# A change to a kernel

A Trainium2 kernel in raw Bass. Each change is traced through the code before it is run; then its result is given, and at the end why.

## The inputs

From the reference program:

~~~python
D_MODEL = 1024
BATCH = 1
SEQ = 512
DEPTH = 1
MEM_LEN = 256
HG_HEADS = 4
HG_KEY_DIM = 128
HG_VAL_DIM = 128
HG_KW = HG_HEADS * HG_KEY_DIM
HG_VW = HG_HEADS * HG_VAL_DIM
HG_CHUNK = 64
ATT_Q_HEADS = 8
ATT_KV_HEADS = 2
ATT_GROUP = ATT_Q_HEADS // ATT_KV_HEADS
ATT_HEAD_DIM = 64
ATT_QW = ATT_Q_HEADS * ATT_HEAD_DIM
ATT_KVW = ATT_KV_HEADS * ATT_HEAD_DIM
WINDOW = 128
ATT_BLOCK = 128
ROPE_THETA = 500000.0
ROT_DIM = ATT_HEAD_DIM // 4
MEM_HEADS = 4
MEM_HEAD_DIM = D_MODEL // MEM_HEADS
D_FF = 2816
CONV_WIDTH = 3
NORM_EPS = 1e-6
IN_SPLITS = (HG_KW, HG_KW, HG_KW, HG_VW, HG_VW, ATT_QW, ATT_KVW, ATT_KVW, D_MODEL, D_MODEL)
IN_COLS = sum(IN_SPLITS)
SPLIT_IDX = [int(c) for c in np.cumsum(IN_SPLITS)[:-1]]
CHUNK = 64
Q_BLOCK = 128
EPS = 1e-6
MLA_HEADS = 8
MLA_NOPE = 64
MLA_ROPE = 32
MLA_V = 64
MLA_Q_RANK = 384
MLA_KV_RANK = 256
ROPE_BASE = 10000.0
MLA_WIDTH = MLA_HEADS * MLA_V
DSA_HEADS = 8
DSA_HEAD_DIM = 64
DSA_WIDTH = DSA_HEADS * DSA_HEAD_DIM
def setup_inputs(seed=0):
    out = dict(first_inputs(seed))
    for name, value in second_inputs(seed + 1).items():
        if name != "x":
            out[name + "_2"] = value
    return out
def setup_inputs(seed=0):
    import zlib
    import numpy as np
    out = dict(_drawn_inputs(seed))
    spreads = {}
    factors = {'norm_mix': 4.625,
     'lower_bounds': 3.299,
     'hg_norm': 6.87,
     'attn_sink': 8.0,
     'norm_mem': 8.0,
     'norm_mem_kv': 8.0,
     'norm_ffn': 3.68,
     'conv_b': 8.0,
     'final_norm': 2.766,
     'norm_g_2': 4.432,
     'g_q_lat_2': 8.0,
     'g_kv_lat_2': 8.0}
    for name, (base, spread) in spreads.items():
        noise = np.random.default_rng([zlib.crc32(name.encode()), seed]).standard_normal(out[name].shape)
        drawn = base * np.exp(spread * noise) if base else spread * noise
        out[name] = __import__('jax').numpy.asarray(drawn.astype(out[name].dtype))
    for name, factor in factors.items():
        out[name] = (out[name] * factor).astype(out[name].dtype)
    return out
~~~

## The kernel

This version passes the check below. Parts that the changes do not touch are left out, as marked.

~~~python
from contextlib import ExitStack
import numpy as np
import concourse.bass as bass
from concourse import mybir
F32, F32R, I32 = mybir.dt.float32, mybir.dt.float32r, mybir.dt.int32
ACT = mybir.ActivationFunctionType
ALU = mybir.AluOpType
AX = mybir.AxisListType
P = 128
S = 512
ST = S // P
D = 1024
# ... lines 13 to 29 left out
RUN = 32
# ... lines 31 to 38 left out
IDXW_SCALE = IDX_HEADS ** -0.5
# ... lines 40 to 59 left out
MEM_ORDER = [("k", 0, 0), ("k", 0, 1), ("q", 0, 0), ("q", 0, 1)] + [m for step in MEM_STEPS for m in step]
# ... lines 61 to 75 left out
for _name, _need in STREAM:
    FIRST[_name] = len(ENDS)
    for _k in _need:
        _slots += _k
        ENDS.append(_slots)
FULL, REST = divmod(_slots, RAW)
SLOTS = (FULL + (REST > 0)) * RAW
def running(table):
    at, n = {}, 0
    for name, count in table:
        at[name] = n
        n += count
# ... lines 88 to 92 left out
SPLIT, _ = running([("mix", DC), ("rec", 4), ("att", 4), ("merged", DC), ("memory", DC), ("mem", DC),
                    ("mem_out", DC), ("ffn", DC), ("hidden", FC), ("mix2", DC), ("q_lat", 3),
                    ("c_kv", 2), ("y_a", 4), ("y_b", 4), ("merged2", DC)])
IN_BANKS = {SPLIT[n] + c for n in ("mix", "merged", "memory", "mem", "ffn", "hidden", "mix2", "q_lat", "merged2")
            for c in range({"hidden": FC, "q_lat": 3}.get(n, DC))}
NORMS = ["mix", "memory", "mem", "ffn", "final", "mix2", "q_lat", "c_kv", "out"]
CHUNKS = {n: {"q_lat": 3, "c_kv": 2}.get(n, DC) for n in NORMS}
SQUARE, _ = running([(n, CHUNKS[n]) for n in NORMS[1:]])
ADDED, _ = running([(n, CHUNKS[n] - 1) for n in NORMS[1:]])
TURNED, _ = running([(f"head{h}", 1) for h in range(HG_HEADS)] + [("v_a", 1)] + [(f"mem{h}", 2) for h in range(MEM_HEADS)]
                    + [("v_b", 4)])
SILU, _ = running([("q_r", 4), ("g_r", 4), ("z_a", 4), ("z_b", 4)])
HALF_DONE, _ = running([("rec_mix", DC // 2), ("att_mix", DC // 2), ("uq", 3), ("ukv_k", 3), ("ukv_v", 3),
                        ("a_mix", DC // 2), ("b_mix", DC // 2)])
ROTATE, _ = running([("first", 5), ("second", 3)])
# ... lines 108 to 110 left out
    return 0, i + 1
KINDS = {
    "window": dict(heads=[0, 4, 1, 5, 2, 6, 3, 7], keys=band, per_round=8, banks=1, out="att", group=2),
    "memory": dict(heads=list(range(MEM_HEADS)), keys=lambda i: (0, 2), per_round=4, banks=2, out="mem_out", group=1),
    "mla": dict(heads=list(range(8)), keys=causal, per_round=8, banks=1, out="y_a", group=2),
    "dsa": dict(heads=list(range(8)), keys=causal, per_round=8, banks=1, out="y_b", group=2),
}
KINDS["window"]["serves"] = [(1, slice(0, S)), (0, slice(0, 2 * P)), (2, slice(P, S)), (3, slice(2 * P, S))]
# ... lines 119 to 132 stand in the diff
    n = range(a // size, (b - 1) // size + 1)
    return [(items[i], max(a - size * i, 0), min(b - size * i, size)) for i in n]
VALUE_STEPS = [[("v_b", 0)], [("v_b", 1)], [("v_b", 2), ("v_b", 3)], [("v_b", 4), ("v_b", 5)], [("v_b", 6)], [("v_b", 7)]]
def dsa_pieces(s):
    if s < 8:
        return pieces(6 * s, 6 * s + 6, DSA_ITEMS[2:8], BLK)
    whole = [(item, 0, BLK) for item in VALUE_STEPS[s - 8]] if s < 14 else []
    return whole + (pieces(4 * (s - 12), 4 * (s - 11), DSA_ITEMS[16:18], BLK) if s >= 12 else [])
def dsa_done(s):
    return [item for item, a, b in dsa_pieces(s) if b == BLK]
def mix_pieces(s):
    out = []
    for n in range(16 + 72 * s // 16, 16 + 72 * (s + 1) // 16):
        p, w = divmod(n, 24)
        k, i = (4 * p + w // 8, w % 8) if w < 16 else (4 * p + 2 + (w - 16) // 4, w % 4)
        out.append((k, i))
# ... lines 149 to 153 left out
NORM_LAG = 1
# ... lines 155 to 165 left out
def build(nc, stream, xT, memT, pos, vecs, ident_d, const_r, const_a, const_d, sink_d, relb_d, gvec, x1_d, out_d):
    with ExitStack() as ctx:
# ... lines 168 to 174 left out
        def place(name, shape, dt=F32, at=None):
            size = 4 * int(np.prod(shape[1:]))
            off = aligned(size) if at is None else at
            assert off + size <= 229344, (name, off + size)
            if at is None:
                top[0] = off + size
            return nc.alloc_sbuf_tensor_at(name, shape, dt, offset=off)
# ... lines 182 to 189 left out
        ident = place("ident", [P, P])
# ... lines 191 to 194 left out
        sums0 = aligned()
        sums = place("sums", [P, S])
        std = place("std", [P, S])
        rstd0 = aligned()
        rstd = place("rstd", [P, S])
        nt0 = aligned()
        nt = place("nt", [P, 2, S])
# ... lines 202 to 208 stand in the diff
        ocol = place("ocol", [P, 16])
        tick = place("tick", [P, 2])
        warm = place("warm", [P, len(NORMS) + 2])
        g12 = place("g12", [P, DC])
        OVER = top[0] = aligned()
        cA = place("cA", [P, COLS_A])
        cR = place("cR", [P, COLS_R], F32R)
# ... lines 216 to 279 left out
        u0 = aligned()
# ... lines 281 to 283 left out
        uH = place("uH", [P, DC, S], F32R, at=u0)
        uL = place("uL", [P, 5, S], F32R, at=u0 + 4 * 8 * S)
        eps = place("eps", [P, P], at=u0 + 4 * 13 * S)
# ... lines 287 to 342 left out
        def bank(b):
            return pair[b // 2][:, S * (b % 2):S * (b % 2) + S]
# ... lines 345 to 391 left out
        a_sc, a_max, a_neg, a_exp, a_prob, a_turn, a_pt, a_pv = (
# ... lines 393 to 443 left out
        def _(pe):
            mm = nc.tensor.matmul
# ... lines 446 to 452 left out
            def norm_sum(name, width=S):
# ... lines 454 to 456 left out
                mm(bank(7)[:, :width], ones[:, :], sums[:, :width], start=True, stop=True).then_inc(sum_done, 1)
# ... lines 458 to 470 left out
            def weight(r, j):
                cs = slice(P * j, P * j + P)
# ... lines 473 to 475 left out
            def project_two(stage, xs, inputs):
                g = FIRST[stage]
                outs, slots = [open_bank(g), open_bank(g + 1)], []
                order = [(0, 0), (0, 1), (1, 0), (1, 1)] + [(n, k) for k in range(2, len(xs)) for n in range(2)]
# ... lines 480 to 501 left out
            def turn_chunk(stage, raw, at, k, tiles=ST):
                out_of_bank(pe, FIRST[stage] + raw)
                out = open_bank(FIRST[stage] + at)
                for t in range(tiles):
                    cs = slice(P * t, P * t + P)
# ... lines 507 to 527 left out
            def rotate(name, n, src, raw, perm, at=None, to=None):
# ... lines 529 to 536 left out
                mm(out, perm, src, start=True, stop=True).then_inc(rot_done, 1)
# ... lines 538 to 556 left out
            def token_scales(heads):
                for h in heads:
                    pe.wait_ge(o_diag, h + 1)
                    mm(bank((5, 6, 7, 4)[h]), ones[:, :], kk[:, 1, h, :], start=True, stop=True).then_inc(o_wide, 1)
            def recurrence(beside):
# ... lines 562 to 564 left out
                def turn_logs(h):
# ... lines 566 to 568 left out
                    for d in range(2):
                        for i in range(ST):
                            cs = slice(P * i, P * i + P)
# ... lines 572 to 589 left out
                def tile_decays(h, i):
# ... lines 591 to 594 left out
                    for d, name in enumerate(("Df", "Db")):
                        for x, low in ((lftH, False), (lftL, True)):
                            for g in range(2):
                                rows = slice(HALF * g, HALF * g + HALF)
                                last = mm(bank(2 + 2 * d + g)[:, :LQ], x[rows, d, i, :], c_r(name, 0, LQ)[rows, :],
                                          start=not low, stop=low)
                    last.then_inc(dec_done, 1)
                def tile_scores(h, i):
# ... lines 603 to 608 left out
                    for l in range(1, LEVELS):
                        xs = slice(P * (l - 1), P * l)
                        mm(pair[3][:, P * l:P * l + P], X[:, n % 2, 1, xs], X[:, n % 2, 0, xs], start=True, stop=True)
                    cs = slice(P * i, P * i + P)
                    if i == 0:
                        pe.wait_ge(k_made, h + 1)
                    mm(pair[3][:, :P], xk[:, cs], xq[:, cs], start=True, stop=True)
                    mm(pair[3][:, P * LEVELS:], kfb[:, cs], qT[:, h, cs], start=True, stop=True).then_inc(sc_done, 1)
                def cross_scores(h):
# ... lines 618 to 624 left out
                    for j in range(ST):
# ... lines 626 to 628 left out
                        mm(out[:, P * t:P * t + P], e[:, near_k[j]:near_k[j] + P], e[:, near_q[t]:near_q[t] + P], start=True, stop=True)
                        f = 2 if j < 2 else 0
                        at, step = far_q[f]
                        last = mm(out[:, P * f:P * f + 2 * P].rearrange("p (t k) -> p t k", t=2), e[:, far_k[j]:far_k[j] + P],
                                  e[:, at:at + 2 * step].rearrange("p (t k) -> p t k", t=2)[:, :, :P], start=True, stop=True)
                    last.then_inc(cross_done, 1)
                def output(h):
# ... lines 636 to 641 left out
                    for j in range(ST):
                        last = mm(bank(2), vr[:, j, P * h:P * h + P], Sg[:, j, :], start=j == 0, stop=j == ST - 1)
# ... lines 644 to 648 left out
                for n in range(2):
                    pe.wait_ge(spreads, n + 1)
                    mm(bank(6 + n), c_a("pick", 0, P), wide[:, n, :], start=True, stop=True).then_inc(widened, 1)
# ... lines 652 to 654 left out
                beside(0, 0)
                for h in range(HG_HEADS):
# ... lines 657 to 660 left out
                    beside(h, 1)
                    tile_decays(h, 2)
                    tile_scores(h, 1)
                    if more:
                        beside(h, 2)
# ... lines 666 to 673 left out
                    else:
                        beside(h, 3 if more else 2)
# ... lines 676 to 680 left out
                    if not more:
                        beside(h, 3)
                    if more:
                        tile_decays(h + 1, 0)
                    beside(h, 4)
                    if more:
                        beside(h + 1, 0)
                    output(h)
            def attention(name, terms, value, probs, turned, beside=lambda s: None, tail=lambda n: None):
                kind = KINDS[name]
                units, u0, n, group = kind["units"], kind["first"], len(kind["units"]), kind["group"]
# ... lines 692 to 719 stand in the diff
                    pe.wait_ge(a_pt, u0 + ST * (js[-1] + 1))
                    ahead = 2 if banks == 1 else 1
                    if ST * js[0] % per == 0 and rnd >= ahead:
                        pe.wait_ge(nt_made, k0 + banks * (rnd - ahead + 1))
                    for bk in range(banks):
                        out = bank(6 + (rnd % 2 if banks == 1 else bk))
                        for n_t, (t, qs) in enumerate(kind["serves"]):
                            for j in js:
                                w, rows = value(kind["heads"][j], t, bk)
# ... lines 729 to 746 stand in the diff
                g = FIRST[stage] + k
                if i == 0:
                    open_bank(g)
                    if half <= 0:
                        open_slot()
                r = (n_slot[0] - 1) % SPL
                x, n = (n_parts[i], DC) if gate else (branch[i], 4)
# ... lines 754 to 759 left out
            def project_part(stage, c, xs, a, b):
# ... lines 761 to 765 left out
                for k in range(a, b):
                    last = three(bank(g % 2), weight(r, k), xs[k], k == 0, k == len(xs) - 1)
                if b == len(xs):
                    last.then_inc(multiplied, 1)
            def head_rows(h):
                return slice(64 * (h % 2), 64 * (h % 2) + 64)
            n_parts = parts(nH, nL, DC)
            pe.wait_ge(ones_set, 2)
            for p in range(DC // 2):
                pe.wait_ge(mix_added, p + 1)
                for i in range(ST):
                    last = mm(bank(7)[:, i:i + 1], mix_sq[:, 2 * p, P * i:P * i + P], ones[:, 0:1],
# ... lines 778 to 781 left out
            for i in range(ST):
                last = mm(bank(6)[:, P * i:P * i + P], ocol[:, i:i + 1].broadcast_to([P, P]), ident[:, :], start=True, stop=True)
# ... lines 784 to 789 left out
            def head_beside(h, j):
# ... lines 791 to 794 left out
                elif h + 1 == HG_HEADS:
                    if j == 1:
                        project("k_a", 0, 1, n_parts)
                    if j < 2:
                        for c in (2 * j, 2 * j + 1):
                            rotate("first", c, qa[:, c, :], FIRST["q_a"] + c, c_a("perm", 0, P), q_turn(c))
                    elif j == 2:
                        project("v_a", 0, 1, n_parts)
                    elif j == 3:
                        turn_chunk("v_a", 0, 1, TURNED["v_a"])
                        rotate("first", 4, ka[:, :], FIRST["k_a"], c_a("perm", 0, P), FIRST["k_turn"])
# ... lines 806 to 818 left out
            def window_terms(h, i, keys):
                rows = slice(64 * (h // 4), 64 * (h // 4) + 64)
                return [(qa[rows, h % 4, P * i:P * i + P], ka[rows, keys])]
            def window_value(h, t, bk):
                rows = slice(64 * (h // 4), 64 * (h // 4) + 64)
# ... lines 824 to 829 left out
            attention("window", window_terms, window_value, wx, wPT, rec_beside,
# ... lines 831 to 834 left out
            norm_sum("memory", MEM)
# ... lines 836 to 845 left out
            pe.wait_ge(nl_made, SPLIT["memory"] + DC)
# ... lines 847 to 871 left out
            mm(bank(6), eps[:, :], sums[:, :], start=False, stop=True).then_inc(sum_done, 1)
            project("q_lat", 1, 2, u_parts)
            project("c_kv", 0, 2, u_parts)
            def relative_bias(a, b):
                rows = slice(0, REL_BUCKETS)
                mm(bank(7)[0:8, :b - a], relb[:, :], c_d("onehot", a, b)[rows, :], start=True, stop=True).then_inc(gv_done, 1)
# ... lines 878 to 886 left out
            for i in range(ST):
                cs = slice(P * i, P * i + P)
                last = nc.tensor.transpose(bank(4)[:, cs], pk[:, cs], ident[:, :])
            last.then_inc(rep_done, 1)
            mm(bank(2), c_d("rep_k", 0, P), pk[:, :], start=True, stop=True).then_inc(rep_done, 1)
            mm(bank(3), c_d("rep_r", 0, P), pk[:, :], start=True, stop=True).then_inc(rep_done, 1)
# ... lines 893 to 998 left out
        def _(act):
# ... lines 1000 to 1005 left out
            def product(stage, c):
                g = FIRST[stage] + c
                per = {"uq": 2, "ukv_k": 4, "ukv_v": 4}.get(stage)
                if per is not None and c % per < per - 1:
                    act.wait_ge(half_done, HALF_DONE[stage] + c // per * (per - 1) + c % per + 1)
# ... lines 1011 to 1013 left out
            def copy_out(stage, c, dst, cols=None, scale=1.0):
                b, free = product(stage, c)
                A(dst, b if cols is None else cols(b), ACT.Copy, scale=scale).then_inc(free, 1)
# ... lines 1017 to 1026 left out
            def deviation(name, width=S):
# ... lines 1028 to 1031 left out
                A(std[:, :width], bank(7)[:, :width], ACT.Sqrt, scale=1.0 / (P * CHUNKS[name]), bias=EPS).then_inc(std_made, 1)
# ... lines 1033 to 1046 left out
            def high(name, c, dst, width=S):
                k = SPLIT[name] + c
                act.wait_ge(nt_made, k + 1)
                A(dst, split_at(k, width), ACT.Copy).then_inc(nh_made, 1)
# ... lines 1051 to 1060 left out
            def head_out(h, j):
                stage = f"head{h}"
                if j < 2:
                    b, free = product(stage, j)
                    A(kk[:, j, h, :], b, ACT.Sigmoid).then_inc(free, 1)
# ... lines 1066 to 1074 left out
            def recurrence(beside):
# ... lines 1076 to 1079 left out
                def logs_high(h):
                    act.wait_ge(lf_turned, h + 1)
                    A(lftH[:, :, :, :].rearrange("p d t k -> p (d t k)"), pair[1][:, :], ACT.Copy).then_inc(lh_made, 1)
# ... lines 1083 to 1091 left out
                def cross_copies(h):
# ... lines 1093 to 1095 left out
                    for j in range(ST):
                        for a, b in ((0, P * j), (P * j + P, S)):
                            if b > a:
                                last = A(Sg[:, j, a:b], bank(2 + (j + 1) % ST)[:, a:b], ACT.Copy)
# ... lines 1100 to 1111 left out
                A(sinA[:, :], bank(6), ACT.Copy).then_inc(tables, 1)
# ... lines 1113 to 1115 left out
                beside(0, 0)
                for h in range(HG_HEADS):
# ... lines 1118 to 1120 left out
                    beside(h, 1)
# ... lines 1122 to 1125 left out
                    beside(h, 2)
# ... lines 1127 to 1129 left out
                    beside(h, 3)
                    if more:
                        decays(n + UNITS + 1, LQ)
                    beside(h, 4)
                    if more:
                        beside(h + 1, 0)
                    if not more:
                        act.wait_ge(o_sum, 1)
                        A(ocol[:, 0:4 * h], bank(3)[:, 0:4 * h], ACT.Sqrt, scale=1.0 / P, bias=EPS).then_inc(o_std, 1)
                    act.wait_ge(o_done, h + 1)
                    A(kk[:, 0, h, :], bank(2), ACT.Square).then_inc(o_sq, 1)
                    A(qT[:, h, :], bank(2), ACT.Copy).then_inc(o_out, 1)
            def last_deviation():
                act.wait_ge(o_sum, 2)
                A(ocol[:, 12:16], bank(4)[:, 0:4], ACT.Sqrt, scale=1.0 / P, bias=EPS).then_inc(o_std, 1)
            def attention(name, probs, turned, dst, sink=False, beside=lambda s: None, tail=lambda n: None):
                kind = KINDS[name]
                units, u0, n, group = kind["units"], kind["first"], len(kind["units"]), kind["group"]
                per, banks = kind["per_round"], kind["banks"]
                turn_lag, _, out_lag = kind["lags"]
# ... lines 1150 to 1182 stand in the diff
            def mix_out(stage, k, sg, before=None):
                if k % 4 < 2:
                    c, ring = 2 * (k // 4) + k % 4, sg.shape[1]
                    y = 4 * (c // 2) + 2 + c % 2
                    if c >= ring:
                        out_of_bank(act, FIRST[stage] + y - 2 * ring)
                    elif before is not None:
                        out_of_bank(act, FIRST[before] + y + 2 * (DC - ring))
                    bk, free = product(stage, k)
                    A(sg[:, c % ring, :], bk, ACT.Sigmoid).then_inc(free, 1)
            def merge(stage, sg, dst, name, before, beside=lambda p: None):
                for k in range(16):
                    mix_out(stage, k, sg, before)
                    if k % 4 == 1:
                        beside(k // 4)
# ... lines 1198 to 1205 left out
            act.dma_start(ident[:, :], ident_d).then_inc(ld_id, 16)
# ... lines 1207 to 1216 left out
            A(ocol[:, :ST], bank(7)[:, :ST], ACT.Sqrt, scale=1.0 / D, bias=EPS).then_inc(std_made, 1)
# ... lines 1218 to 1249 left out
            attention("window", wx, wPT, attH, sink=True,
                      beside=lambda s: [mix_out("rec_mix", k, sgA) for k in mix_done(s)])
            barrier()
            act.dma_start(memx[:, :, :], memT).then_inc(ld_mem, 16)
            merge("att_mix", sgA, mgH, "merged", "rec_mix",
                  lambda p: squares("memory", memx, lambda c: act.wait_ge(ld_mem, 16), MEM, (2 * p, 2 * p + 1)))
            deviation("memory", MEM)
            for c in range(DC):
                high("memory", c, mnH[:, c, :], MEM)
# ... lines 1259 to 1289 left out
            for c in range(DC):
                out_of_bank(act, FIRST["down"] + c)
                A(uH[:, c, :], hT[:, c, :], ACT.Copy, scale=g12[:, c:c + 1]).then_inc(uh_made, 1)
                for n, total in ((0, sums), (1, sums2)):
# ... lines 1294 to 1299 left out
                    A(sq[:, a % 2, :] if c else total[:, :], hT[:, c, :], ACT.Square,
                      scale=vcol("final_norm", c) if n else 1.0).then_inc(sq_made, 1)
# ... lines 1302 to 1304 left out
            A(std[:, :], bank(6), ACT.Sqrt, scale=1.0 / D, bias=EPS * EPS).then_inc(std_made, 1)
            act.wait_ge(r_made, NORMS.index("final") + 1)
            A(bank(2), sums2[:, :], ACT.Copy).then_inc(scale_out, 1)
            A(std[:, :], bank(7), ACT.Sqrt, scale=1.0 / D, bias=EPS).then_inc(std_made, 1)
# ... lines 1309 to 1320 left out
            A(wtok[:, :, :], bank(4).rearrange("p (t k) -> p t k", k=P)[:, :, 64:64 + IDX_HEADS], ACT.Copy,
              scale=IDXW_SCALE).then_inc(rep_out, 1)
            for n, (b, dst) in enumerate(((2, ki), (3, kp))):
                act.wait_ge(rep_done, 2 + n)
                A(dst[:, :], bank(b), ACT.Copy).then_inc(rep_out, 1)
            def index_relu(n):
                w = P * (n // 2 + 2)
                act.wait_ge(t_sc, n + 1)
                for half in range(2):
                    two = pair[1 + half][:, :].rearrange("p (b t) -> p b t", b=2)[:, :, :w]
                    A(two, two, ACT.Relu, scale=IDX_SCALE).then_inc(t_relu, 1)
            sigmoids("z_a", [1])
            act.wait_ge(gv_done, 1)
            A(gv[:, :S], bank(7)[0:8, :], ACT.Copy).then_inc(gv_out, 1)
# ... lines 1335 to 1337 left out
            A(gv[:, S:], bank(7)[0:8, :TOEP - S], ACT.Copy).then_inc(gv_out, 1)
# ... lines 1339 to 1386 left out
            A(ycol[:, :], bank(0)[:, :ST], ACT.Sqrt, scale=1.0 / D, bias=EPS).then_inc(std_made, 1)
            act.wait_ge(r_made, NORMS.index("out") + 1)
            for i in range(ST):
                act.wait_ge(y_turned, i + 1)
                A(yo[:, i, S:], bank(OUT_BANK[i][1]), ACT.Copy, scale=ycol[:, i:i + 1]).then_inc(y_right, 1)
        @block.vector
        def _(dve):
# ... lines 1394 to 1444 left out
            def silu(stage, chunks, dst, scale=None):
                for c in chunks:
                    dve.wait_ge(sg_made, SILU[stage] + c + 1)
                    b, free = product(stage, c)
                    sg = sgb[:, (SILU[stage] + c) % 2, :]
                    if scale is None:
                        V.tensor_tensor(dst[:, c, :], b, sg, ALU.mult).then_inc(free, 1)
                    else:
                        V.scalar_tensor_tensor(out=dst[:, c, :], in0=b, scalar=scale, in1=sg,
                                               op0=ALU.mult, op1=ALU.mult).then_inc(free, 1)
# ... lines 1455 to 1466 left out
            def residual(stage, name, chunks=range(DC), after=lambda c: None):
                for c in chunks:
                    b, free = product(stage, c)
                    V.tensor_tensor(hT[:, c, :], b, hT[:, c, :], ALU.add).then_inc(free, 1)
# ... lines 1471 to 1493 left out
            def recurrence():
# ... lines 1495 to 1499 left out
                def keys(h):
                    for d in range(2):
                        own(V.tensor_scalar(kk[:, d, h, :], kk[:, d, h, :], lb(2, d, h), lb(1, d, h), ALU.mult, ALU.add))
                    if h:
                        dve.wait_ge(sc_done, ST * h)
                    V.tensor_tensor(kfb[:, :], kk[:, 0, h, :], kk[:, 1, h, :], ALU.add).then_inc(k_made, 1)
# ... lines 1506 to 1527 left out
                def tile(h, i):
# ... lines 1529 to 1532 left out
                    cs = slice(P * i, P * i + P)
                    for l in range(1, LEVELS):
# ... lines 1535 to 1546 left out
                        xs = slice(P * (l - 1), P * l)
# ... lines 1548 to 1569 left out
                def queries(h):
                    dve.wait_ge(sg_made, SILU["q_r"] + h + 1)
                    b, free = product(f"head{h}", 2)
                    V.scalar_tensor_tensor(out=qT[:, h, :], in0=b, scalar=HG_SCALE, in1=sgb[:, h % 2, :],
                                           op0=ALU.mult, op1=ALU.mult).then_inc(free, 1)
# ... lines 1575 to 1590 left out
                def turn_queries(c):
                    rotate("first", c, qa[:, c, :], cosA[:, :], sinA[:, :], q_turn(c))
                for h in range(HG_HEADS):
# ... lines 1594 to 1617 left out
                    else:
                        rotate("first", 4, ka[:, :], cosA[:, :], sinA[:, :], FIRST["k_turn"])
            def token_diagonals(n, heads):
                dve.wait_ge(o_std, n)
                cols = slice(4 * heads[0], 4 * heads[-1] + 4)
                own(V.reciprocal(ocol[:, cols], ocol[:, cols]))
                for h in heads:
                    for i in range(ST):
                        last = V.tensor_scalar(kk[:, 1, h, P * i:P * i + P], ident[:, :], ocol[:, 4 * h + i:4 * h + i + 1], None,
# ... lines 1627 to 1640 left out
            def rotary_angles():
# ... lines 1642 to 1649 left out
                src = ang[:, None, :].broadcast_to([P, 2, RUN])
                for piece in (PI_A, PI_B, PI_C):
                    own(V.scalar_tensor_tensor(out=rest[:, :, :], in0=turn[:, :, :], scalar=-piece, in1=src,
                                               op0=ALU.mult, op1=ALU.add))
                    src = rest[:, :, :]
# ... lines 1655 to 1666 left out
                V.tensor_scalar(cosA[:, :], bank(7), vcol("still", 0), None, ALU.add).then_inc(tables, 1)
            def attention(name, x_buf, scale, mask, hi, lo, bias=None, sink=False, gate=None,
                          beside=lambda s: None, tail=lambda n: None):
                kind = KINDS[name]
                units, u0, n, group = kind["units"], kind["first"], len(kind["units"]), kind["group"]
                per, banks = kind["per_round"], kind["banks"]
                out_lag = kind["lags"][2]
# ... lines 1674 to 1684 stand in the diff
                        src, by = sx, 1.0
                    V.tensor_tensor_reduce(out=sx, in0=src, in1=mask(i), scale=by, scalar=LOWEST, op0=ALU.add,
                                           op1=ALU.max, accum_out=st[:, 0:1]).then_inc(a_max, 1)
                    dve.wait_ge(a_max, u + 1)
                    if sink:
                        V.tensor_scalar(st[:, 1:2], st[:, 0:1], sinks[:, h:h + 1], -1.0, ALU.max, ALU.mult).then_inc(a_neg, 1)
                    else:
                        V.tensor_scalar(st[:, 1:2], st[:, 0:1], -1.0, None, ALU.mult).then_inc(a_neg, 1)
# ... lines 1693 to 1699 stand in the diff
                        own(V.tensor_tensor(st[:, 4:5], st[:, 2:3], st[:, 3:4], ALU.add))
# ... lines 1701 to 1719 stand in the diff
                            out = open_split(kind["out"], c)
                            dve.wait_ge(a_pv, kind["first_head"] + (y + 1) // ST)
                            src = bank(6 + (rnd % 2 if banks == 1 else bk))
                            if gate is None:
# ... lines 1724 to 1731 stand in the diff
                p = c // 2
                out_of_bank(dve, FIRST[stage] + 4 * p + c % 2)
                g = FIRST[stage] + 4 * p + 2 + c % 2
                if c % 2:
                    dve.wait_ge(multiplied, ENDS[g])
                else:
                    dve.wait_ge(half_done, HALF_DONE[stage] + p + 1)
                use(c, bank(g % 2), sg[:, c % sg.shape[1], :], freed[g % 2])
            def first_branch(stage, c, sg, mt):
                mix_branch(stage, c, sg, lambda c, src, g, free:
                           V.tensor_tensor(mt[:, c, :], src, g, ALU.mult).then_inc(free, 1))
            def merge(stage, sg, mt, name, hi, lo, beside=lambda p: None):
                def use(c, src, g, free):
                    out = open_split(name, c)
                    V.tensor_tensor(bank(2 + c % 2), src, g, ALU.mult).then_inc(free, 1)
# ... lines 1747 to 1750 left out
                for p in range(DC // 2):
                    beside(p)
# ... lines 1753 to 1794 left out
            attention("window", wx, ATT_SCALE, band_mask, attH, attL, sink=True,
                      beside=lambda s: [first_branch("rec_mix", c, sgA, mtA) for c in branches_done(s)],
                      tail=lambda n: first_branch("rec_mix", 6 + n, sgA, mtA))
            barrier()
            def add_memory(p):
                for c in (2 * p, 2 * p + 1):
                    if c:
                        accumulate("memory", c, MEM)
            merge("att_mix", sgA, mtA, "merged", mgH, mgL, add_memory)
            inverse("memory", MEM)
# ... lines 1805 to 1812 left out
            norm("memory", memx, "norm_mem_kv", mnH, mnL, MEM,
# ... lines 1814 to 1820 left out
            def mem_query(h, b):
                bk, free = product("mem", MEM_ORDER.index(("q", h, b)))
                V.tensor_tensor(mq[:, 2 * h + b, :], bk, rstd[:, :], ALU.mult).then_inc(free, 1)
# ... lines 1824 to 1839 left out
            for j in range(FC):
                w = [vcol("conv_w", 3 * j + t) for t in range(3)]
                x, y = gpad[:, j % 2, :], cv[:, j % 2, :]
                b, free = product("up", 2 * j)
                V.tensor_tensor(x[:, 1:S + 1], b, rstd[:, :], ALU.mult).then_inc(free, 1)
# ... lines 1845 to 1853 left out
                b, free = product("up", 2 * j + 1)
                V.tensor_tensor(fu[:, j % 2, :], b, sgb[:, j % 2, :], ALU.mult).then_inc(free, 1)
# ... lines 1856 to 1867 left out
            for c in range(DC):
                if c >= 2:
                    add_squares(c - 1)
                b, free = product("down", c)
                V.tensor_tensor(hT[:, c, :], b, hT[:, c, :], ALU.add).then_inc(free, 1)
# ... lines 1873 to 1879 left out
            def scaled(stage, c, dst):
                b, free = product(stage, c)
                V.tensor_tensor(dst[:, c, :], b, sums2[:, :], ALU.mult).then_inc(free, 1)
# ... lines 1883 to 1976 left out
            attention("dsa", dx, ATT_SCALE, top_mask, ybH, ybL, gate=zb, bias=head_bias,
                      beside=lambda s: [first_branch("a_mix", c, sgD, mtD) for c in branches_done(s)],
# ... lines 1979 to 1982 left out
            for c in range(DC):
                b, free = product("out2", c)
                V.tensor_tensor(hT[:, c, :], b, hT[:, c, :], ALU.add).then_inc(free, 1)
# ... lines 1986 to 2069 left out
def weight_stream(a):
# ... lines 2071 to 2109 left out
    for h in range(HG_HEADS):
        cs = slice(P * h, P * h + P)
# ... lines 2112 to 2130 left out
    named.update(conv_w=conv, lower=lower, inv_freq=inv, still=still)
# ... lines 2132 to 2155 left out
~~~

## The check

Each version is built for the chip and then run in the instruction-level simulator with its race detector on. The run must end, and the outputs must be finite and agree with the reference within bounds. A version can fail by a data race, a semaphore race, a deadlock, NaN or inf, wrong values, a read of memory that it has not written, or a refusal by the build. The simulator fills memory that was never written with NaN and refuses most reads of bytes that still belong to an earlier tile.

## Change 1, to the kernel above

~~~diff
--- before.py
+++ after.py
@@ -119,14 +119,46 @@
 KINDS["memory"]["serves"] = [(0, slice(0, S)), (1, slice(0, S))]
 for _n in ("mla", "dsa"):
     KINDS[_n]["serves"] = [(t, slice(P * t, S)) for t in range(ST)]
+KINDS["window"]["order"] = [[0, 3], [1], [2]]
+KINDS["memory"]["order"] = [[i] for i in range(ST)]
+for _n in ("mla", "dsa"):
+    KINDS[_n]["order"] = [[0, 2], [1], [3]]
+def last_before(kind, x, same):
+    n = [y + 1 for y in range(x) if kind["batch"][y] != kind["batch"][x] and same[y] == same[x]]
+    return max(n, default=0)
+def lay_out(kind, first):
+    g, heads, keys = kind["group"], kind["heads"], kind["keys"]
+    for name in ("units", "place", "batch", "side", "row", "at", "batches", "shares", "ends_head"):
+        kind[name] = []
+    for j in range(0, len(heads), g):
+        share = 0
+        for tiles in kind["order"]:
+            b = len(kind["batches"])
+            kind["batches"].append([])
+            kind["shares"].append([ST * (j // g) + share + n for n in range(len(tiles))])
+            share += len(tiles)
+            at = 0
+            for i in tiles:
+                for w in range(g):
+                    kind["batches"][b].append(len(kind["units"]))
+                    kind["units"].append((heads[j + w], i))
+                    kind["place"].append(j + w)
+                    kind["batch"].append(b)
+                    kind["side"].append(w if g == 2 else b % 2)
+                    kind["row"].append((2 * b + w) % 4 if g == 2 else b % 4)
+                    kind["at"].append(P * at)
+                at += keys(i)[1] - keys(i)[0]
+            kind["ends_head"].append(share == ST)
+    n = range(len(kind["units"]))
+    kind["side_done"] = [max(y + 1 for y in kind["batches"][kind["batch"][x]] if kind["side"][y] == kind["side"][x]) for x in n]
+    kind["side_free"] = [last_before(kind, x, kind["side"]) for x in n]
+    kind["row_free"] = [last_before(kind, x, kind["row"]) for x in n]
+    kind["first"], kind["first_head"] = first, first // ST
+    kind["lags"] = (3, 5, 7) if g == 1 else (1, 2, 3)
+    return first + len(kind["units"])
 _u = 0
 for _k in KINDS.values():
-    _g = _k["group"]
-    _k["units"] = [(_k["heads"][j + w], i) for j in range(0, len(_k["heads"]), _g) for i in range(ST) for w in range(_g)]
-    _k["place"] = [j + w for j in range(0, len(_k["heads"]), _g) for i in range(ST) for w in range(_g)]
-    _k["first"], _k["first_head"] = _u, _u // ST
-    _u += len(_k["units"])
-    _k["lags"] = (3, 5, 7) if _g == 1 else (1, 2, 3)
+    _u = lay_out(_k, _u)
 DSA_ITEMS = [("q_b", c) for c in range(4)] + [("k_b", c) for c in range(4)] + [("v_b", j) for j in range(8)] + [
     ("z_b", c) for c in range(4)]
 def pieces(a, b, items, size):
@@ -202,7 +234,7 @@
         sgb0 = aligned()
         sgb = place("sgb", [P, 2, S])
         vraw = place("vraw", [P, 2, S])
-        stat = place("stat", [P, 4, 8])
+        stat = place("stat", [P, 8, 8])
         lbs = place("lbs", [P, 64])
         sinks = place("sinks", [P, 8])
         ycol = place("ycol", [P, ST])
@@ -692,28 +724,31 @@
                 per, banks, k0 = kind["per_round"], kind["banks"], SPLIT[kind["out"]]
                 turn_lag, pv_lag, _ = kind["lags"]
                 def scores(s):
-                    xs = range(group * s, group * s + group)
-                    if xs[-1] >= 2:
-                        pe.wait_ge(a_max, u0 + xs[-1] - 1)
-                    tiles = []
-                    for x in xs:
-                        a, b = kind["keys"](units[x][1])
-                        tiles.append((bank(2 + (u0 + x) % 2)[:, :P * (b - a)], terms(*units[x], slice(P * a, P * b))))
-                    count = len(tiles[0][1])
-                    for t in range(count):
-                        for out, pairs in tiles:
-                            last = mm(out, *pairs[t], start=t == 0, stop=t == count - 1)
-                            if t == count - 1:
-                                last.then_inc(a_sc, 1)
+                    xs = kind["batches"][s]
+                    free = kind["side_free"][xs[-1]]
+                    if free:
+                        pe.wait_ge(a_max, u0 + free)
+                    for n_x in range(0, len(xs), group):
+                        tiles = []
+                        for x in xs[n_x:n_x + group]:
+                            a, b = kind["keys"](units[x][1])
+                            at = kind["at"][x]
+                            tiles.append((bank(2 + kind["side"][x])[:, at:at + P * (b - a)], terms(*units[x], slice(P * a, P * b))))
+                        count = len(tiles[0][1])
+                        for t in range(count):
+                            for out, pairs in tiles:
+                                last = mm(out, *pairs[t], start=t == 0, stop=t == count - 1)
+                                if t == count - 1:
+                                    last.then_inc(a_sc, 1)
                 def turn_probs(x):
                     (h, i), u = units[x], u0 + x
                     a, b = kind["keys"](i)
                     pe.wait_ge(a_prob, u + 1)
-                    if x >= 2:
-                        pe.wait_ge(a_pt, u - 1)
+                    if kind["side_free"][x]:
+                        pe.wait_ge(a_pt, u0 + kind["side_free"][x])
                     for t in range(b - a):
-                        cs = slice(P * t, P * t + P)
-                        last = nc.tensor.transpose(bank(4 + u % 2)[:, cs], probs[:, u % 4, cs], ident[:, :])
+                        cs = slice(kind["at"][x] + P * t, kind["at"][x] + P * t + P)
+                        last = nc.tensor.transpose(bank(4 + kind["side"][x])[:, cs], probs[:, kind["row"][x], cs], ident[:, :])
                     last.then_inc(a_turn, 1)
                 def weigh(js):
                     rnd = ST * js[0] // per
@@ -729,18 +764,18 @@
                                 last = mm(out[rows, qs], w, turned[:, j % 2, t, qs], start=n_t == 0,
                                           stop=n_t == len(kind["serves"]) - 1)
                     last.then_inc(a_pv, len(js))
-                steps = n // group
+                steps = len(kind["batches"])
                 for s in range(steps + pv_lag):
                     if s < steps:
                         scores(s)
-                        beside(s)
+                        for n_b in kind["shares"][s]:
+                            beside(n_b)
                     else:
                         tail(s - steps)
-                    y = group * (s - pv_lag) + group - 1
-                    if y >= 0 and units[y][1] == ST - 1:
-                        weigh(kind["place"][y + 1 - group:y + 1])
+                    if s >= pv_lag and kind["ends_head"][s - pv_lag]:
+                        weigh([kind["place"][x] for x in kind["batches"][s - pv_lag][-group:]])
                     if 0 <= s - turn_lag < steps:
-                        for x in range(group * (s - turn_lag), group * (s - turn_lag) + group):
+                        for x in kind["batches"][s - turn_lag]:
                             turn_probs(x)
             def mix_part(stage, k, branch, i):
                 gate, half = k % 4 < 2, k % 4 - 2
@@ -1150,33 +1185,35 @@
                 def exponents(x):
                     (h, i), u = units[x], u0 + x
                     a, b = kind["keys"](i)
-                    st = stat[:, u % 4, :]
+                    st = stat[:, u % 8, :]
                     act.wait_ge(a_neg, u + 1)
                     if sink:
                         A(st[:, 3:4], sinks[:, h:h + 1], ACT.Exp, bias=st[:, 1:2])
-                    px = probs[:, u % 4, :P * (b - a)]
+                    px = probs[:, kind["row"][x], kind["at"][x]:kind["at"][x] + P * (b - a)]
                     A(px, px, ACT.Exp, bias=st[:, 1:2], accum_out=st[:, 2:3]).then_inc(a_exp, 1)
                 def turned_probs(x):
                     (h, i), u, j = units[x], u0 + x, kind["place"][x]
                     a, b = kind["keys"](i)
-                    act.wait_ge(a_turn, u + 1)
+                    act.wait_ge(a_turn, u0 + kind["side_done"][x])
                     if i == 0 and j >= 2:
                         act.wait_ge(a_pv, kind["first_head"] + j - j % group - (2 - group))
                     A(turned[:, j % 2, a:b, P * i:P * i + P],
-                      bank(4 + u % 2)[:, :P * (b - a)].rearrange("p (t q) -> p t q", q=P), ACT.Copy).then_inc(a_pt, 1)
-                steps = n // group
+                      bank(4 + kind["side"][x])[:, kind["at"][x]:kind["at"][x] + P * (b - a)].rearrange("p (t q) -> p t q", q=P),
+                      ACT.Copy).then_inc(a_pt, 1)
+                steps = len(kind["batches"])
                 for s in range(steps + out_lag + 2):
                     if s < steps:
-                        for x in range(group * s, group * s + group):
+                        for x in kind["batches"][s]:
                             exponents(x)
-                        beside(s)
+                        for n_b in kind["shares"][s]:
+                            beside(n_b)
                     elif s < steps + 2:
                         tail(s - steps)
                     if 0 <= s - turn_lag < steps:
-                        for x in range(group * (s - turn_lag), group * (s - turn_lag) + group):
+                        for x in kind["batches"][s - turn_lag]:
                             turned_probs(x)
-                    y = group * (s - out_lag - 1) + group - 1
-                    if 0 <= y < n and y % per == per - 1:
+                    if 0 <= s - out_lag - 1 < steps and kind["ends_head"][s - out_lag - 1]:
+                        y = kind["batches"][s - out_lag - 1][-1]
                         for bk in range(banks):
                             c = (y // per) * banks + bk
                             high(kind["out"], c, dst[:, c, :])
@@ -1674,11 +1711,11 @@
                 def row_max(x):
                     (h, i), u = units[x], u0 + x
                     a, b = kind["keys"](i)
-                    w, st = P * (b - a), stat[:, u % 4, :]
-                    dve.wait_ge(a_sc, u + 1)
-                    if x >= 4:
-                        dve.wait_ge(a_turn, u - 3)
-                    sx, src, by = x_buf[:, u % 4, :w], bank(2 + u % 2)[:, :w], scale
+                    cs, st = slice(kind["at"][x], kind["at"][x] + P * (b - a)), stat[:, u % 8, :]
+                    dve.wait_ge(a_sc, u0 + kind["side_done"][x])
+                    if kind["row_free"][x]:
+                        dve.wait_ge(a_turn, u0 + kind["row_free"][x])
+                    sx, src, by = x_buf[:, kind["row"][x], cs], bank(2 + kind["side"][x])[:, cs], scale
                     if bias is not None:
                         own(V.scalar_tensor_tensor(out=sx, in0=src, scalar=scale, in1=bias(h, i),
                                                    op0=ALU.mult, op1=ALU.add))
@@ -1693,7 +1730,7 @@
                 def normalise(x):
                     (h, i), u = units[x], u0 + x
                     a, b = kind["keys"](i)
-                    px, st = x_buf[:, u % 4, :P * (b - a)], stat[:, u % 4, :]
+                    px, st = x_buf[:, kind["row"][x], kind["at"][x]:kind["at"][x] + P * (b - a)], stat[:, u % 8, :]
                     dve.wait_ge(a_exp, u + 1)
                     total = st[:, 2:3]
                     if sink:
@@ -1701,19 +1738,20 @@
                         total = st[:, 4:5]
                     own(V.reciprocal(st[:, 5:6], total))
                     V.tensor_scalar(px, px, st[:, 5:6], None, ALU.mult).then_inc(a_prob, 1)
-                steps = n // group
+                steps = len(kind["batches"])
                 for s in range(steps + out_lag + 3):
                     if 0 <= s - NORM_LAG < steps:
-                        for x in range(group * (s - NORM_LAG), group * (s - NORM_LAG) + group):
+                        for x in kind["batches"][s - NORM_LAG]:
                             normalise(x)
                     if s < steps:
-                        for x in range(group * s, group * s + group):
+                        for x in kind["batches"][s]:
                             row_max(x)
-                        beside(s)
+                        for n_b in kind["shares"][s]:
+                            beside(n_b)
                     elif s < steps + 2:
                         tail(s - steps)
-                    y = group * (s - out_lag) + group - 1
-                    if 0 <= y < n and y % per == per - 1:
+                    if 0 <= s - out_lag < steps and kind["ends_head"][s - out_lag]:
+                        y = kind["batches"][s - out_lag][-1]
                         rnd = y // per
                         for bk in range(banks):
                             c = rnd * banks + bk
@@ -1724,8 +1762,8 @@
                                 V.tensor_copy(out, src).then_inc(nt_made, 1)
                             else:
                                 V.tensor_tensor(out, src, gate[:, c, :], ALU.mult).then_inc(nt_made, 1)
-                    y = group * (s - out_lag - 2) + group - 1
-                    if 0 <= y < n and y % per == per - 1:
+                    if 0 <= s - out_lag - 2 < steps and kind["ends_head"][s - out_lag - 2]:
+                        y = kind["batches"][s - out_lag - 2][-1]
                         for bk in range(banks):
                             low(kind["out"], (y // per) * banks + bk, hi, lo)
             def mix_branch(stage, c, sg, use):
~~~

### Trace

1. The diff in order.
 - Host tables: `order` packs query tiles into batches. `lay_out` fills `units`, `place`, `batch`, `side`, `row`, `at`, `shares`, `ends_head`, `side_done`, `side_free`, `row_free`.
 - `stat` grows from 4 to 8 rows, 128 bytes per partition.
 - PE `scores` writes banks 2 and 3 at column `at`; it waits on `a_max` and increments `a_sc`.
 - PE `turn_probs` writes banks 4 and 5; waits on `a_prob` and `a_pt`, increments `a_turn`.
 - PE loop: steps become batches, and `weigh` goes by `ends_head`.
 - ACT `exponents` and `turned_probs` get new rows, columns and waits; `high` is moved.
 - DVE `row_max`, `normalise`, output and `low` likewise.

2. Do the packed widths fit a bank? `causal` ends in `return 0, i + 1`. For mla and dsa the batches [0,2], [1], [3] are 1+3=4, 2 and 4 tiles of 128, at most 512 fp32 columns. The body of `band` is left out. `serves` gives t=0 to query tiles 0-1, t=2 to 1-3 and t=3 to 2-3, which fits widths 2, 3, 3, 2. Batch [0,3] is then 4 tiles, with `at` 0 and 256, exactly 2 KiB.

3. Does the SBUF row fit as well? mla and dsa already used tile 3 at 512 columns. For the window, `x_buf[:, row, 256:512]` goes past the old widest use of 384. The `place` line of `wx` is left out and the diff does not change it. No printed line proves or contradicts a width of 512. This stays an open risk.

4. Tables for the first pair, g=2. Batch 0 has units 0..3 = (hA,0),(hB,0),(hA,t),(hB,t), sides 0,1,0,1, rows 0,1,0,1. Batch 1 has units 4,5 in rows 2,3. Batch 2 has units 6,7 in rows 0,1. Batch 3 has units 8..11 in rows 2,3. `side_done` is 3,4,3,4 for batch 0. Unit 4 has `side_free` 3; unit 5 has 4. Unit 6 has `row_free` 3, unit 7 has 4. Unit 8 has `row_free` 5. `first` is 0, 32, 48, 80, so kinds still start on even units.

5. Can PE write a score bank while DVE reads it? `row_max(0)` waits for `a_sc` >= 3, so units 0 and 2, both in bank 2, are complete. Unit 3 may still be in flight, but in bank 3. PE matmuls complete in program order, so the count names the units. Batch 1 takes `side_free[xs[-1]]` = 4 and waits for `a_max` >= 4, which covers the last reads of both banks. For dsa the bank is read by the `own(...)` operation ahead of the one that increments `a_max`. No conflict remains.

6. Does the second `start=True` in a bank hurt unit 0? The Trainium skill's PSUM page says it clears the bits of the bank, not the data. The loop over `n_x` finishes all `count` terms of the first pair before the second pair starts, and interleaved tiles go to different banks. Unit 0 never accumulates again, so its sums stand.

7. Transpose banks. `turn_probs(2)` shares bank 4 with unit 0. ACT's `turned_probs(0)` waits for `a_turn` >= 3, so it reads only after both transposes. Unit 4 waits for `a_pt` >= 3, the copy of unit 2. Because `last_before` excludes the same batch, unit 2 does not wait for the copy of unit 0; an in-batch cycle is absent.

8. Reuse of probability rows. Batch 2 rewrites row 0 after `a_turn` >= 3, when both parts of batch 0 in that row are transposed. Middle trip: unit 8 writes row 2 after `a_turn` >= 5, the transpose of unit 4. Parts in one row occupy disjoint columns, so DVE may write one while ACT exponentiates the other.

9. Are eight `stat` rows enough? Two adjacent batches hold at most 4+2=6 units. At step s DVE normalises batch s-1 before `row_max` of batch s. Unit 8 reuses row 0 after `normalise(0)` has waited for `a_exp` and used it. Four rows would have collided; eight close it.

10. Deadlock, g=2, lags 1,2,3. PE step s: scores s, shares, weigh s-2, turn s-1. DVE: normalise s-1, `row_max` s, shares. ACT: exponents s, shares, turned s-1. Scores s needs `a_max` of batch s-1, from DVE step s-1. `row_max` s needs the turn of s-2, from PE step s-1. Turn s-1 needs `a_prob` from the start of DVE step s, whose `a_exp` comes from ACT step s-1, and `a_pt` of s-2 from ACT step s-1. ACT then needs turn s-2 from PE step s-1. Every wait points backwards or earlier in the step.

11. Shares: pair 0 gives [0,1],[2],[3] and pair 3 ends with 15. All 16 calls keep their order on all three engines and follow scores, exponents and row maxima. A second PE share can wait for the consumer of the first, which depends on PE work already issued, the scores among it. Bodies of `rec_beside` and similar are left out; the order between shares is unchanged.

12. `weigh`: batch 2 ends a head pair, and its last two places are 0,1. It waits for `a_pt` >= 8, all units of both heads. At PE step 4 it precedes the turn of batch 3. ACT's unit 8 (i=0, j=2) waits for `a_pv` >= first_head+2 before it overwrites `turned`. Unit 10 follows unit 8 on ACT. The new i order writes the same columns.

13. Does the faster round rate upset the output ring? Round r: weigh at PE step 3r+4, output at DVE 3r+5, high at ACT 3r+6, low at DVE 3r+7. Round 2's weigh at step 10 needs `nt_made` of round 0, made at DVE step 5. Output r comes after low of r-2 at 3r+1, so two `nt` rows suffice. For the last batch 11, weigh is at step 13 of 0..13, output at 14 and low at 16 of 0..17, high at 15 of 0..16. All loops reach them; `y` = 31 gives rnd 3.

14. Memory, g=1: one unit per batch, side b%2, row b%4, `side_free` x-1, `row_free` x-3, lags 3,5,7. These equal the old waits, since 32 is divisible by 4. `ends_head` falls on every fourth unit and weighs one place. The `a_pv` wait remains j-1.

15. New order 0,2,1,3 with masks: `mask(i)` and `bias(h, i)` still go by tile. Their builders are left out, but totals at each pair's end are unchanged. The `stat` growth of 128 bytes shifts later buffers slightly; the address total cannot be formed.

16. Weighing: printed waits cover both parts of each shared bank and row, and the step order has no cycle. The riskiest new access is PE filling the second half of a bank near its reader, closed by `dve.wait_ge(a_sc, u0 + kind["side_done"][x])` and its ACT twin. What remains is the unseen width of `wx`. The forecast is a pass, with an out-of-bounds row as the main alternative.

Verdict before the run: it passes the check (chance of passing: 77 in 100).

### Result

The version passed the check. It also gave the right result on a Trainium2 chip.

## Why change 1 passed

A near version failed with a data race:

~~~text
PsumBankConflict: PSUM bank conflict (core 0): DVE READ(pair1) and the earlier PE WRITE(pair1) both use PSUM bank 2, partitions 0-31, and nothing orders them: the earlier instruction is PE instruction #1174 and engine DVE is only synchronized with PE instructions through #1172.
Prior Instruction I-1718 :  PE Matmult out=[dt.float32@pair1_set+256:[[1024, 128], [1, 256]]] in=[dt.float32@ka_80_set+256:[[512, 64], [1, 256]], dt.float32@qa_79_set+384:[[2048, 64], [1, 128]]] start_tensor_calc=True stop_tensor_calc=True tile_size=(64, 128) tile_position=(0, 0)  update:S[a_sc]++1
[cut]
~~~

From that version to this one:

~~~diff
--- before.py
+++ after.py
@@ -151,4 +151,5 @@
             kind["ends_head"].append(share == ST)
     n = range(len(kind["units"]))
+    kind["side_done"] = [max(y + 1 for y in kind["batches"][kind["batch"][x]] if kind["side"][y] == kind["side"][x]) for x in n]
     kind["side_free"] = [last_before(kind, x, kind["side"]) for x in n]
     kind["row_free"] = [last_before(kind, x, kind["row"]) for x in n]
@@ -1194,5 +1195,5 @@
                     (h, i), u, j = units[x], u0 + x, kind["place"][x]
                     a, b = kind["keys"](i)
-                    act.wait_ge(a_turn, u + 1)
+                    act.wait_ge(a_turn, u0 + kind["side_done"][x])
                     if i == 0 and j >= 2:
                         act.wait_ge(a_pv, kind["first_head"] + j - j % group - (2 - group))
@@ -1712,5 +1713,5 @@
                     a, b = kind["keys"](i)
                     cs, st = slice(kind["at"][x], kind["at"][x] + P * (b - a)), stat[:, u % 8, :]
-                    dve.wait_ge(a_sc, u + 1)
+                    dve.wait_ge(a_sc, u0 + kind["side_done"][x])
                     if kind["row_free"][x]:
                         dve.wait_ge(a_turn, u0 + kind["row_free"][x])
~~~

The weakest place is a score bank that holds two query tiles at once. In the window kind, `[[0, 3], [1], [2]]` puts unit 0 (head 0, tile 0) at column 0 and unit 2 (head 0, tile 3) at column 256 of bank 2. DVE may not read unit 0 while PE still writes unit 2, although the columns are disjoint. The Trainium skill's PSUM page states the rule: two engines may not access one bank × 32-partition quadrant at once, and guards go by bank, not by address.

`dve.wait_ge(a_sc, u0 + kind["side_done"][x])` keeps it. For unit 0 `side_done` is 3, so DVE waits until unit 2's matmul is done. Unit 3 may still run, but in bank 3.

The near version waited for `u + 1` = 1. Its message names that pair: PE instruction #1174 writes `pair1_set+256` from `qa_79_set+384`, which is head 0, tile 3, with keys from 256. DVE reads bank 2 synchronized only through #1172.

`act.wait_ge(a_turn, u0 + kind["side_done"][x])` gives the same cover to the transposes in banks 4 and 5. No run shows that line missing alone. Across batches, `side_free` makes PE wait for the last DVE or ACT use of each bank.

The trace in hindsight. The forecast was right. Step 5 decided it, with `a_sc` >= 3 for `row_max(0)`; step 7 did the same for the transposes. Step 9 is false where it says "Four rows would have collided"; its count of 6 units in two adjacent batches is right, but they are never live together. DVE finishes `normalise` of batch s-1, which waits on `a_exp`, before `row_max` of batch s, so at most 4 units are live, and units 4 and 5 would reuse rows 0 and 1 after `normalise(0..3)`. The open doubt in step 3 about the width of `wx` is settled: no out-of-bounds access appeared. The message also confirms step 2's width 2 for tile 3. Steps 3, 11 and 15 rested on left-out lines: `wx`, the `beside` bodies, and the masks and biases.

To carry over. When several tiles of work are packed into one PSUM bank and share a 32-partition quadrant, check that every reader on another engine waits for the last write to that bank in the batch, not only for the write of its own columns, unless the writer waits for that read before it writes the bank again.
